# A change to a kernel

A Trainium2 kernel in raw Bass. Each change is traced through the code before it is run; then its result is given, and at the end why.

## The inputs

From the reference program:

~~~python
D_MODEL = 1024
BATCH = 1
SEQ = 512
DEPTH = 1
SSD_EXPAND = 2
D_INNER = SSD_EXPAND * D_MODEL
SSD_HEAD_DIM = 64
SSD_HEADS = D_INNER // SSD_HEAD_DIM
SSD_GROUPS = 8
SSD_STATE = 128
SSD_CONV = 5
SSD_CHUNK = 128
CONV_DIM = D_INNER + 2 * SSD_GROUPS * SSD_STATE
ATTN_HEAD_DIM = 64
ATTN_Q_HEADS = D_MODEL // ATTN_HEAD_DIM
ATTN_KV_HEADS = 4
ATTN_WIDTH = ATTN_Q_HEADS * ATTN_HEAD_DIM
KV_WIDTH = ATTN_KV_HEADS * ATTN_HEAD_DIM
WINDOW = 128
BLOCK = 128
N_BUCKETS = 32
MAX_DISTANCE = 128
D_FF = 4 * D_MODEL
EPS = 1e-6
IN_SPLITS = (D_INNER, CONV_DIM, 2 * SSD_HEADS, ATTN_WIDTH, KV_WIDTH, KV_WIDTH, 2 * D_MODEL)
N_IN = sum(IN_SPLITS)
DEPTH_2 = 2
N_A_LAYERS = DEPTH_2 // 2
N_B_LAYERS = DEPTH_2 - N_A_LAYERS
CHUNK = 128
A_WIDTH = 2 * D_MODEL
A_GROUPS = 8
A_GROUP_CH = A_WIDTH // A_GROUPS
HEAD_DIM = 64
N_Q_HEADS = D_MODEL // HEAD_DIM
N_KV_HEADS = 4
Q_PER_KV = N_Q_HEADS // N_KV_HEADS
B_WIDTH = N_Q_HEADS * HEAD_DIM
KV_WIDTH_2 = N_KV_HEADS * HEAD_DIM
def setup_inputs(seed=0):
    out = dict(first_inputs(seed))
    for name, value in second_inputs(seed + 1).items():
        if name != "x":
            out[name + "_2"] = value
    return out
def setup_inputs(seed=0):
    import zlib
    import numpy as np
    out = dict(_drawn_inputs(seed))
    spreads = {}
    factors = {'attn_sink': 8.0, 'a_ln_g_2': 3.626, 'a_ln_b_2': 8.0}
    for name, (base, spread) in spreads.items():
        noise = np.random.default_rng([zlib.crc32(name.encode()), seed]).standard_normal(out[name].shape)
        drawn = base * np.exp(spread * noise) if base else spread * noise
        out[name] = __import__('jax').numpy.asarray(drawn.astype(out[name].dtype))
    for name, factor in factors.items():
        out[name] = (out[name] * factor).astype(out[name].dtype)
    return out
~~~

## The kernel

This version passes the check below. Parts that the changes do not touch are left out, as marked.

~~~python
from contextlib import ExitStack
import math
import numpy as np
import concourse.bass as bass
from concourse import mybir
F32 = mybir.dt.float32
FR = mybir.dt.float32r
ALU = mybir.AluOpType
ACT = mybir.ActivationFunctionType
AX = mybir.AxisListType
P = 128
TOK = 512
NT = TOK // P
DM = 1024
KT = DM // P
# ... lines 16 to 19 left out
HP = 64
GW = R * HP
NH = G * R
NQ = 16
EPS = 1e-6
NEG = -1.0e30
P_X0, P_Z, P_KV, P_SSD, P_QG, P_GA, P_AO, P_WO = 0, 2, 12, 13, 17, 21, 23, 25
P_MLP, P_V, P_UZ, P_A2O, P_KV2, P_QZ, P_BO, NPAN = 27, 43, 47, 55, 59, 60, 64, 66
O_X0, O_Z, O_KV, O_SSD, O_QG, O_GA, O_AO, O_WO = 0, 2, 12, 13, 15, 19, 21, 23
O_MLP, O_V, O_UZ, O_A2O, O_KV2, O_QZ, O_BO = 25, 37, 41, 49, 51, 52, 56
# ... lines 30 to 37 left out
C_ID, C_U, C_L, C_SLOPE = 0, 128, 256, 384
NCONST = 400
class Chain:
    def __init__(self, eng, sem):
        self.eng, self.sem, self.n, self.i, self.n0, self.per = eng, sem, 0, None, 0, 0
# ... lines 43 to 58 left out
def two_blocks(nc, d, out):
    ctx = ExitStack()
    with ctx:
        map_start = (nc.sbuf_base + 31) // 32 * 32
        def at(name, offset, shape, dt=F32):
            return nc.alloc_sbuf_tensor_at(name, shape, dt, offset=map_start + offset)
        def sem(name):
            return ctx.enter_context(nc.semaphore(name))
        KB = 1024
        A0, B0, W0, RAW0, X0, R0, C0 = 0, 32 * KB, 96 * KB, 128 * KB, 144 * KB, 160 * KB, 198 * KB
# ... lines 69 to 83 left out
        small = at("small", c_at + 4 * KB + 512, [P, 80])
        ssq = at("ssq", c_at + 5 * KB - 192, [P, NT * G])
        assert c_at + 5 * KB - 192 + 128 <= 212863
        ident = const[:, C_ID:C_ID + P]
# ... lines 88 to 115 left out
        sq_t = at("sq_t", B0 + 62 * KB, [P, GW])
        u_raw = at("u_raw", R0 + 16 * KB, [P, 4, TOK])
        u_acc = at("u_acc", R0 + 24 * KB, [P, 4, TOK])
# ... lines 119 to 125 stand in the diff
        k_ll1 = [at("k_ll1a", B0 + 42 * KB, [P, TOK], FR), at("k_ll1b", B0 + 9 * KB, [P, TOK], FR)]
        q_hl0 = at("q_hl0", R0 + 30 * KB, [P, 4, TOK], FR)
        q_hl1 = [at("q_hl1a", B0 + 32 * KB, [P, 4, TOK], FR), at("q_hl1b", B0 + 1 * KB, [P, 4, TOK], FR)]
        mix = at("mix", R0, [P, NT, DM])
        o1 = at("o1", X0, [P, NT, DM])
# ... lines 131 to 140 stand in the diff
        o_lo = [at(f"o_lo{k}", B0 + o * KB, [P, TOK], FR) for k, o in enumerate((28, 48, 50, 52))]
        ga = at("ga", B0 + 32 * KB, [P, NT, DM])
        gt = at("gt", B0 + 54 * KB, [P, 4, NCOL])
        bgate = at("bgate", B0 + 62 * KB, [P, NCOL])
        o2 = at("o2", B0 + 32 * KB, [P, NT, DM])
        b_hi = at("b_hi", B0, [P, KT, TOK], FR)
        b_lo = at("b_lo", B0 + 16 * KB, [P, KT, TOK], FR)
# ... lines 148 to 163 left out
        class Spare:
            def __init__(self, name, hi, lo):
                self.tiles_hi = [at(f"{name}_hi{k}", o, [P, NCOL], FR) for k, o in enumerate(hi)]
                self.tiles_lo = [at(f"{name}_lo{k}", o, [P, NCOL], FR) for k, o in enumerate(lo)]
            def hi(self, k):
                return self.tiles_hi[k][:, :]
            def lo(self, k):
# ... lines 171 to 175 left out
        mb = [ctx.enter_context(nc.psum_tensor(f"main{m}", [P, 512], F32)) for m in range(4)]
        ab = [ctx.enter_context(nc.psum_tensor(f"aux{m}", [P, 512], F32)) for m in range(4)]
# ... lines 178 to 184 left out
        def one_up(count):
            return count + 1
# ... lines 187 to 193 left out
        def make_hi(eng, p, k, first=False):
# ... lines 195 to 198 left out
            eng.activation(w_hi[:, k, :], raw[:, k, :], ACT.Copy).then_inc(hi_done, 1)
        def make_lo(eng, p, k):
            eng.wait_ge(hi_done, p * 8 + k + 1)
            eng.tensor_tensor(w_lo[:, k, :], raw[:, k, :], w_hi[:, k, :].bitcast(F32),
                              ALU.subtract).then_inc(lo_done, 1)
        def spare_hi(eng, spare, p, k):
            if k % 2 == 0:
                eng.wait_ge(raw_landed[k // 2], (p + 1) * 16)
            eng.activation(spare.hi(k), raw[:, k, :], ACT.Copy).then_inc(hi_done, 1)
        def spare_lo(eng, spare, p, k):
# ... lines 209 to 211 left out
            eng.tensor_tensor(spare.lo(k), raw[:, k, :], spare.hi(k).bitcast(F32), ALU.subtract).then_inc(lo_done, 1)
        def next_hi(eng, p, k):
# ... lines 214 to 216 left out
            eng.activation(w_hi[:, k, :], raw[:, k, :], ACT.Copy).then_inc(hi_done, 1)
        def main_step(eng, p, k, act_hi, act_lo, feature_major, og, first=True, last=True, free_wait=True,
                      before=None, after=None):
            eng.wait_ge(lo_done, p * 8 + k + 1)
            for m in range(4):
                if first and k == 0 and free_wait:
                    eng.wait_ge(bank_free, (og - 1) * 4 + m + 1)
                if before is not None:
                    before(m)
                c = slice(m * P, m * P + P)
                if feature_major:
                    passes = [(w_hi[:, k, c], act_hi), (w_hi[:, k, c], act_lo), (w_lo[:, k, c], act_hi)]
                else:
                    passes = [(act_hi[:, c], w_hi[:, k, :]), (act_hi[:, c], w_lo[:, k, :]), (act_lo[:, c], w_hi[:, k, :])]
                for n, (lhs, rhs) in enumerate(passes):
                    mm = eng.matmul(mb[m][:, :], lhs, rhs, start=(first and k == 0 and n == 0),
                                    stop=(last and k == KT - 1 and n == 2))
                if m == 3:
                    mm.then_inc(step_done, 1)
                elif last and k == KT - 1:
                    mm.then_inc(bank_full, 1)
                if after is not None:
                    after(m)
        def part_step(eng, p, k, act_hi, act_lo, feature_major, og, part, first=True, last=True, spare=None):
# ... lines 241 to 276 left out
        class NormOperand:
            def __init__(self, name, src, outs, tiles=KT, src_col=0, banks=(0, 1)):
                self.src, self.outs, self.tiles, self.src_col = src, outs, tiles, src_col
                self.banks = [ab[b] if isinstance(b, int) else b for b in banks]
                self.turned, self.hi, self.ready = sem(name + "_turned"), sem(name + "_hi"), sem(name + "_ready")
            def pe(self, eng, ks=None, norm=None):
                for k in ks if ks is not None else range(self.tiles):
                    nb = len(self.banks)
# ... lines 285 to 305 left out
        class HalfOperand:
            def __init__(self, name, src, outs):
                self.src, self.outs = src, outs
                self.turned, self.hi, self.ready = sem(name + "_turned"), sem(name + "_hi"), sem(name + "_ready")
            def bank(self, i):
                return ab[i % 4]
            def at(self, i):
                return i % KT, slice(i // KT * 2 * P, i // KT * 2 * P + 2 * P)
# ... lines 314 to 338 left out
        class RowNorm:
            def __init__(self, i, dst, junk_t, s, scaled=0):
                self.i, self.dst, self.junk, self.s, self.scaled = i, dst, junk_t, s, scaled
# ... lines 342 to 381 left out
        class Residual:
            def __init__(self, i, pan, og, gain_row, s, out_panels=2, home=fb):
                self.i, self.p, self.og, self.gain_row, self.s, self.np, self.fb = i, pan, og, gain_row, s, out_panels, home
# ... lines 385 to 396 left out
            def act_sq(self, eng, n, og=None, ms=range(NT)):
                og = self.og + n if og is None else og
                for m in ms:
# ... lines 400 to 403 left out
                    eng.activation(junk_q[:, :], self.fb[:, m, n * NCOL:(n + 1) * NCOL], ACT.Square,
                                   accum_out=small[:, self.s + i:self.s + i + 1]).then_inc(res_sq, 1)
            def act_sq_bank(self, eng, m, og, p):
# ... lines 407 to 409 left out
                eng.activation(junk_q[:, :], mb[m][:, :], ACT.Square,
                               accum_out=small[:, self.s + i:self.s + i + 1]).then_inc(res_sq, 1)
# ... lines 412 to 478 left out
        def pe_turn(eng, g, part, half):
            bank = part % 2
            if not (isinstance(g, int) and g == 0 and part < 2):
                eng.wait_ge(aux_free[bank], g * 5 + part // 2)
            eng.wait_ge(silu_done, g * 4 + (part + 1 if isinstance(g, int) and g == 0 else (1, 4, 4, 4)[part]))
# ... lines 484 to 509 left out
        def pe_off(eng, g, i, half):
# ... lines 511 to 514 left out
            for n in (2 * i, 2 * i + 1):
                c, dr = OFF[n]
                h = c - 1 if dr == 0 else 2 - c
# ... lines 518 to 531 stand in the diff
            def span(self, c):
                lo = max(c - 1, 0)
                hi = min(c + (1 if self.w == 384 else 0), NT - 1)
                return lo, hi - lo + 1, (lo - (c - 1)) * P
            def act_take_kv(self, eng, p, og):
                for m in range(4):
                    wait_full(eng, p, og, m)
                    dst = kt_sb[:, m, :] if m < 2 else vt_sb[:, m - 2, :]
                    eng.activation(dst, mb[m][:, :], ACT.Copy).then_inc(bank_free, 1)
            def pe_turn_v(self, eng, og):
                for j in range(2):
                    eng.wait_ge(bank_free, og * 4 + 3 + j)
# ... lines 544 to 554 stand in the diff
                    rows = slice(half * HP, half * HP + HP)
                    for to in (half, 1 - half):
                        eng.activation(self.k_hh[half][to * HP:to * HP + HP, :],
                                       kt_sb[rows, bass.ds(j, 1), :].rearrange("p o n -> p (o n)"), ACT.Copy).then_inc(k_hi, 1)
            def dve_take_k(self, eng, j):
                for half in range(2):
                    rows = slice(half * HP, half * HP + HP)
                    eng.wait_ge(k_hi, j * 4 + (self.b * 4 + 2 * half + 2))
                    for to in (half, 1 - half):
                        eng.tensor_tensor(self.k_ll[half][to * HP:to * HP + HP, :], kt_sb[rows, bass.ds(j, 1), :].rearrange("p o n -> p (o n)"),
                                          self.k_hh[half][rows, :].bitcast(F32), ALU.subtract).then_inc(k_lo, 1)
            def act_take_q(self, eng, j, p, og, ms):
                for m in ms:
                    wait_full(eng, p, og, m)
                    for half in range(2):
                        rows = slice(half * HP, half * HP + HP)
                        eng.activation(self.q_hl[half][rows, m, :], mb[m][rows, :], ACT.Copy, scale=self.q_scale(j, half * 4 + m)).then_inc(q_hi, 1)
            def dve_take_q(self, eng, j, ms):
                for m in ms:
                    for half in range(2):
                        rows, other = slice(half * HP, half * HP + HP), slice(HP - half * HP, 2 * HP - half * HP)
                        eng.wait_ge(q_hi, j * 8 + (self.b * 8 + 2 * m + half + 1))
                        lo = eng.scalar_tensor_tensor(self.q_hl[half][other, m, :], mb[m][rows, :], self.q_scale(j, half * 4 + m),
                                                      self.q_hl[half][rows, m, :].bitcast(F32), ALU.mult, ALU.subtract)
                    lo.then_inc(bank_free, 1)
            def pe_logits(self, eng, j, t, c, og):
                half, r = t // 4, t % 4
                if t < 4 and c == 0:
                    eng.wait_ge(bank_free, og * 4 + (t + 1))
# ... lines 584 to 638 stand in the diff
                                             bias[:, off:off + nb * P], scale, self.minus_sink(j, t), ALU.add, ALU.min,
                                             small[:, ng:ng + 1]).then_inc(biased, 1)
            def slope(self, j, t):
                return 2.0 ** (-8.0 * (j * 8 + t + 1) / NQ)
# ... lines 643 to 646 left out
            def dve_minus_sink(self, eng, ch):
                ch(eng.tensor_scalar(ssq[:, self.b * 8:self.b * 8 + NQ], par[:, PC[self.sink]:PC[self.sink] + NQ], -1.0, None, ALU.mult))
            def sink_col(self, j, t):
                return par[:, bass.ds(j * 8 + PC[self.sink] + t, 1)]
            def act_exp(self, eng, j, t, cs):
                q = j * 8 + (self.b * 8 + t)
                ng = 28 + 4 * (t % 2)
# ... lines 654 to 664 stand in the diff
                    eng.activation(small[:, 44 + 4 * (t % 2):48 + 4 * (t % 2)], small[:, ng:ng + NT], ACT.Exp,
# ... lines 666 to 679 stand in the diff
                for c in cs:
                    n = j * 32 + (self.b * 32 + t * 4 + c)
                    lo, nb, off = self.span(c)
                    eng.wait_ge(p_turned, n + 1)
                    if not (t == 0 and c < 2):
# ... lines 685 to 707 stand in the diff
                    self.dve_logits(eng, j, 0)
                    self.dve_take_q(eng, j, [1])
                    self.dve_take_q(eng, j, [2, 3])
                    return
                self.dve_logits(eng, j, 0, [0, 1])
                if op is not None:
                    op.dve(eng, [2])
                self.dve_take_q(eng, j, [1])
                if op is not None:
                    op.dve(eng, [3])
                self.dve_take_q(eng, j, [2])
                self.dve_logits(eng, j, 0, [2, 3])
# ... lines 720 to 733 stand in the diff
        op_mix = NormOperand("op_mix", mix, [to_a(half_k)])
        res1 = Residual(0, P_WO, O_WO, "post_mix", 4, 1)
        norm1 = RowNorm(1, fb, junk, 12, 1)
# ... lines 737 to 873 left out
        def o_at(k):
            return (o_hi[:, k, :], o_lo[k][:, :]) if k < 4 else (a_hi[:, k, :], a_lo[:, k, :])
# ... lines 876 to 881 left out
        f_act, f_sq, f_ready = sem("f_act"), sem("f_sq"), sem("f_ready")
# ... lines 883 to 885 left out
        sp_full, sp_y = sem("sp_full"), sem("sp_y")
        yt_turned, yt_hi, yt_ready = sem("yt_turned"), sem("yt_hi"), sem("yt_ready")
        dist_landed = sem("dist_landed")
        z_tanh, z_gate = sem("z_tanh"), sem("z_gate")
        stored = sem("stored")
        def ao(k):
            return a_hi[:, k, :], a_lo[:, k, :]
# ... lines 893 to 905 left out
        def gate_bias(j):
            v = d["b_gate"][bass.ds(j * NCOL, NCOL)]
            return bass.AP(v.tensor, v.offset, [[0, P], [1, NCOL]])
        block = ctx.enter_context(nc.Block())
        @block.sync
        def _(sp):
            for m in range(NT):
# ... lines 913 to 919 stand in the diff
                    sp.wait_ge(lo_done, (p - 1) * 8 + 2 * q + 2)
                    load_quarter(sp, p, q)
# ... lines 922 to 926 left out
        def _(pool):
# ... lines 928 to 936 left out
            pool.tensor_tensor(wdt_lo[:, :, :], wdt_raw[:, :, :], wdt_hi[:, :, :].bitcast(F32), ALU.subtract).then_inc(dt_w_lo, 1)
# ... lines 938 to 940 left out
            def ssd_pool(gp, half):
# ... lines 942 to 949 left out
                for s in range(12):
# ... lines 951 to 954 left out
                    if isinstance(gp, int):
                        if half == 0 and s == 3:
                            pool.wait_ge(y_ms, 1)
                            f = ssq[:, 0:NORMED * NT]
                            pool.tensor_tensor(f, f, minus_half.broadcast_to((P, NORMED * NT)), ALU.pow).then_inc(y_rs, 1)
# ... lines 960 to 971 left out
            pool.tensor_tensor(f, f, minus_half.broadcast_to((P, (G - NORMED) * NT)), ALU.pow).then_inc(y_rs, 1)
# ... lines 973 to 985 left out
            pool.tensor_tensor(v, v, minus_half.broadcast_to((P, NT)), ALU.pow).then_inc(v_rs, 1)
# ... lines 987 to 996 left out
        def _(act):
# ... lines 998 to 1014 left out
            act.activation(wdt_hi[:, :, :], wdt_raw[:, :, :], ACT.Copy).then_inc(dt_w_hi, 1)
# ... lines 1016 to 1023 left out
            act.activation(dt_t[:, :], ab[2][0:64, :], ACT.Copy).then_inc(dt_act, 1)
            act.wait_ge(dt_dve, 1)
            act.activation(sp_t[2][:, :, :], sp_t[1][:, :, :], ACT.Exp, scale=-1.0).then_inc(dt_act, 1)
            act.activation(sp_t[7][:, 0, :], col("a_log", 0, 64), ACT.Exp).then_inc(dt_act, 1)
            hi(1, range(0, 5))
            act.wait_ge(dt_pe, 3)
            act.activation(cs_sb[:, :, :].rearrange("p c h -> p (c h)"), ab[1][:, 0:256], ACT.Copy).then_inc(dt_act, 1)
            act.wait_ge(dt_act, 4)
            act.activation(e_cs[:, :, :], cs_sb[:, :, :], ACT.Exp).then_inc(dt_act, 1)
            tot = ab[0][:, 0:256].rearrange("p (c h) -> p c h", h=64)
            for step in range(2):
                for dr in range(2):
                    c = 1 + step if dr == 0 else 2 - step
                    act.activation(dec[:, step, dr, :], tot[:, c, dr * NH:(dr + 1) * NH], ACT.Exp).then_inc(dt_act, 1)
            hi(1, range(5, KT))
            act.wait_ge(dt_dve, 3)
            act.activation(e_st[:, :, :], sp_t[6][:, :, :], ACT.Exp).then_inc(dt_act, 1)
            def take_x(p):
                for m in range(4):
                    wait_full(act, p, p, m)
                    act.activation(u_raw[:, m, :], mb[m][:, :], ACT.Copy).then_inc(bank_free, 1)
            def centre(g, taken, pair):
                two = TILES[2 * pair:2 * pair + 2]
                act.wait_ge(bank_free, taken + (max(two) + 1))
                for m in two:
                    act.activation(u_acc[:, m, :], u_raw[:, m, :], ACT.Identity, bias=par[:, bass.ds(g * 4 + (PC["conv_b"] + m), 1)],
                                   scale=par[:, bass.ds(g * 20 + (PC["conv_w"] + m * 5 + 2), 1)]).then_inc(centred, 1)
# ... lines 1051 to 1346 left out
        def _(pe):
            def panel(p, og, operand, feature_major, ready=None, first=True, last=True, free_wait=True, aux=None, k_off=0):
                for k in range(KT):
                    if ready is not None:
                        pe.wait_ge(*ready(k))
                    h, l = operand(k + k_off)
                    main_step(pe, p, k, h, l, feature_major, og, first, last, free_wait)
                    if aux is not None:
                        aux(k)
# ... lines 1356 to 1398 left out
            def dt_under(k):
# ... lines 1400 to 1411 left out
                elif k == 6:
# ... lines 1413 to 1417 left out
                    pe.matmul(ab[3][0:NQ, :], rel_lhs[:, :], rel_hot[:, :], start=True, stop=True).then_inc(rel_pe, 1)
            panel(0, 0, ao, True, free_wait=False, aux=dt_under)
# ... lines 1420 to 1463 left out
            for n in range(2):
                for kp in range(2):
                    def under(k, n=n, kp=kp):
                        if n == 0 and 8 * kp + k + 2 < 16:
                            y_turn(8 * kp + k + 2)
                        if n == 1 and kp == 0 and k == 1:
                            att1.pe_turn_v(pe, O_KV)
                    panel(P_SSD + 2 * n + kp, O_SSD + n, fo, False, ready=lambda k, kp=kp: (op_y.ready, 8 * kp + k + 1),
                          first=(kp == 0), last=(kp == 1), k_off=8 * kp, aux=under)
            def query_panel(p, og, operand, after, under=None, last_head=None):
                for k in range(4):
# ... lines 1475 to 1480 stand in the diff
                    under()
                for m in range(4):
                    for k in range(4, KT):
                        h, l = operand(k)
                        pe.wait_ge(lo_done, p * 8 + k + 1)
                        c = slice(m * P, m * P + P)
                        for n, (lhs, rhs) in enumerate(((w_hi[:, k, c], h), (w_hi[:, k, c], l), (w_lo[:, k, c], h))):
                            mm = pe.matmul(mb[m][:, :], lhs, rhs, start=False, stop=(k == KT - 1 and n == 2))
                        if m == 3:
                            mm.then_inc(step_done, 1)
                        elif k == KT - 1:
                            mm.then_inc(bank_full, 1)
                    after(m)
            def heads(att, op, j, p, og):
                for t in range(KT):
                    def before(m):
# ... lines 1497 to 1504 stand in the diff
                    main_step(pe, p + 1, t, h, l, False, og + 1, before=before, after=after)
# ... lines 1506 to 1522 stand in the diff
            def turn_mix(k):
                if k == 3:
                    pe.wait_ge(ao_mul, 4)
                if k >= 3 and k < 7:
                    op_mix.pe(pe, [k - 3])
            panel(P_AO + 1, O_AO + 1, bo, False, aux=turn_mix)
# ... lines 1529 to 1554 left out
            def gmlp_under(j):
                def aux(k):
                    if k == 0:
                        pe.wait_ge(v_norm, j * NT + NT)
                        pe.wait_ge(ws_masked, j + 1)
                        pe.wait_ge(yt_ready, one_up(j * 4))
                        pe.wait_ge(sp_y, one_up(j * 4))
                    for c in MIX_AT.get(k, ()):
# ... lines 1563 to 1565 left out
                        x.then_inc(sp_full, 1)
                    for t in TURN_AT.get(k, ()):
                        if t == 0:
                            pe.wait_ge(sp_y, one_up(j * 4 + 4))
                        if t >= 2:
                            pe.wait_ge(yt_ready, one_up(j * 4 + t - 1))
                        for c in range(NT):
                            x = pe.transpose(ab[t % 2][:, c * P:c * P + P], sz2[:, c, t * P:t * P + P], ident)
                        x.then_inc(yt_turned, 1)
# ... lines 1575 to 1592 left out
            heads(att2, ao, 0, P_QZ, O_QZ)
            def turn_first_o2():
                pe.wait_ge(z_gate, one_up(NT))
                op_o2.pe(pe, [0, 1])
            def under_q1(m):
                if m < 2:
# ... lines 1599 to 1613 stand in the diff
                    pe.wait_ge(z_gate, one_up(2 * NT))
                    op_o2.pe(pe, [4, 5])
                elif k == 3:
                    op_o2.pe(pe, [6, 7])
            tail_panel(P_BO + 1, O_BO + 1, o_at)
        @block.vector
        def _(dve):
# ... lines 1621 to 1645 left out
            dve.tensor_tensor(t[6], ab[0][:, 0:256].rearrange("p (c h) -> p c h", h=64), cs_sb[:, :, :], ALU.subtract).then_inc(dt_dve, 1)
            dve.tensor_tensor(pick[:, :], ident[:, 0:64], ident[:, 64:P], ALU.add).then_inc(dt_dve, 1)
            dve.wait_ge(dt_act, 11)
            dve.tensor_tensor(cs_hl[64:P, :], ab[2][0:64, :], cs_hl[0:64, :].bitcast(F32), ALU.subtract).then_inc(dt_dve, 1)
            dve.tensor_scalar(cs_sb[:, :, :], cs_sb[:, :, :], -1.0, None, ALU.mult).then_inc(dt_dve, 1)
            dve.wait_ge(rel_pe, 1)
            dve.tensor_copy(rel_row[:, :], ab[3][0:NQ, :]).then_inc(rel_dve, 1)
# ... lines 1653 to 1694 left out
            def ssd_group(gp, half):
                g = gp * 2 + half
                last = isinstance(gp, int) and half == 1
                def weigh(r):
                    dve.wait_ge(decay_done, g * 4 + r + 1)
                    dve.tensor_tensor(dmat[r][:, :, :], cb_m[:, :, :], dmat[r][:, 1:2, :].broadcast_to((P, 2, TOK)), ALU.mult).then_inc(t_done, 1)
# ... lines 1701 to 1790 left out
                    wait_full(dve, P_SSD + 2 * n + 1, O_SSD + n, m)
                    dve.tensor_copy(mix[:, m, n * NCOL:(n + 1) * NCOL], mb[m][:, :]).then_inc(bank_free, 1)
            dve.wait_ge(bank_free, 4 * (O_SSD + 2))
# ... lines 1794 to 1799 stand in the diff
                att1.dve_query(dve, ch, j)
                att1.dve_heads(dve, ch, j)
                dve.wait_ge(bg_landed, j * 16 + 16)
# ... lines 1803 to 1809 stand in the diff
                    y = mix[:, m, bass.ds(j * NCOL, NCOL)]
                    ch(dve.scalar_tensor_tensor(y, gt[:, m, :], 1.0, y, ALU.add, ALU.mult))
            for n in range(2):
                dve.wait_ge(bg_landed, 16 * (3 + n))
                for m in range(NT):
                    wait_full(dve, P_GA + n, O_GA + n, m)
# ... lines 1816 to 1835 left out
            for h in range(2):
                base, ob = P_MLP + 8 * h, O_MLP + 6 * h
                with dve.Fori(0, 4) as i:
# ... lines 1839 to 1841 left out
                    for m in range(4):
                        dve.wait_ge(f_act, i * 4 + (16 * h + m + 1))
                        tile = bass.ds(i * 4 + m, 1)
                        dve.tensor_tensor(f_lo[:, tile, :].rearrange("p o t -> p (o t)"), relu[:, m, :],
                                          f_hi[:, tile, :].rearrange("p o t -> p (o t)").bitcast(F32), ALU.subtract).then_inc(f_ready, 1)
# ... lines 1847 to 1855 left out
            dve.tensor_scalar(small[:, 16:20], s4[0], -1.0 / DI, None, ALU.mult).then_inc(v_mean, 1)
# ... lines 1857 to 1861 left out
            def v_norm_cols(c0):
                c = bass.ds(c0, NCOL)
                for m in range(NT):
                    part = vv[:, m, c]
                    ch.count(dve.scalar_tensor_tensor(part, part, small[:, 16 + m:17 + m], ln_g[:, c], ALU.add, ALU.mult))
                for m in range(NT):
                    ch.wait(NT - 1 - m)
                    part = vv[:, m, c]
                    dve.scalar_tensor_tensor(part, part, small[:, 60 + m:61 + m], ln_b[:, c], ALU.mult, ALU.add).then_inc(v_norm, 1)
# ... lines 1871 to 1873 left out
            def spatial(j):
                dve.wait_ge(sp_full, one_up(j * 4))
                dve.tensor_tensor(ws_cur[:, :, :], wsT[:, bass.ds(j * 2, 2), :], mask_u.unsqueeze(1).broadcast_to((P, 2, P)), ALU.mult).then_inc(ws_masked, 1)
                for c in range(NT):
                    dve.wait_ge(sp_full, one_up(j * 4 + c + 1))
# ... lines 1879 to 1882 left out
                    dve.tensor_tensor(sz2[:, c, :], sz2[:, c, :], gu[:, c, :], ALU.mult).then_inc(sp_y, 1)
            def y_lo(j):
                for k in range(4):
                    dve.wait_ge(yt_hi, j * 4 + k + 1)
                    dve.tensor_tensor(y_dst(j, k, 1), ab[k % 2][:, :], y_dst(j, k, 0).bitcast(F32), ALU.subtract).then_inc(yt_ready, 1)
# ... lines 1888 to 1894 left out
                spatial(j)
                y_lo(j)
            res3.dve_take(dve, 0)
# ... lines 1898 to 1903 stand in the diff
                if j:
                    op_o2.dve(dve, [0, 1])
                att2.dve_query(dve, ch, j, op_o2 if j else None)
                att2.dve_heads(dve, ch, j)
# ... lines 1908 to 1914 stand in the diff
                    ch(dve.scalar_tensor_tensor(gt[:, m, :], gt[:, m, :], 1.0, zt[:, m, :], ALU.add, ALU.mult))
                    o = o2[:, m, j * NCOL:(j + 1) * NCOL]
                    dve.tensor_tensor(o, o, gt[:, m, :], ALU.mult).then_inc(z_gate, 1)
            op_o2.dve(dve, range(4, KT))
# ... lines 1919 to 2037 left out
~~~

## The check

Each version is built for the chip and then run in the instruction-level simulator with its race detector on. The run must end, and the outputs must be finite and agree with the reference within bounds. A version can fail by a data race, a semaphore race, a deadlock, NaN or inf, wrong values, a read of memory that it has not written, or a refusal by the build. The simulator fills memory that was never written with NaN and refuses most reads of bytes that still belong to an earlier tile. The race detector takes semaphore waits and drains, with what follows from them, as order. Queue order serves between TensorE's matmuls and transposes, except in the row-tile case below; on another engine it does not order a compute instruction's write after an earlier compute instruction's read, whatever the distance. It also counts as data races, when nothing orders them, two engines on one PSUM bank and 32-partition quadrant, reads included; two matmuls from different row tiles of one tiling mode into one bank and quadrant; and two Pool instructions in which different Q7 cores both read or both write the same 16 partitions, the cores being counted from each operand's start partition. A wait on an engine's compute instruction covers its earlier compute instructions. Most reads of SBUF or PSUM bytes last written under another tensor's name are refused, padding included.

## Change 1, to the kernel above

~~~diff
--- before.py
+++ after.py
@@ -119,7 +119,7 @@
         off_t = at("off_t", R0 + 36 * KB, [P, 2, GW])
         kt_sb = at("kt_sb", R0 + 16 * KB, [P, 2, TOK])
         vt_sb = at("vt_sb", R0 + 20 * KB, [P, 2, TOK])
-        v_sb = at("v_sb", R0 + 24 * KB, [P, NT, 256])
+        v_hl = at("v_hl", R0 + 20 * KB, [P, 4, NT, P], FR)
         k_hh0 = at("k_hh0", R0 + 28 * KB, [P, TOK], FR)
         k_ll0 = at("k_ll0", B0 + 30 * KB, [P, TOK], FR)
         k_hh1 = [at("k_hh1a", B0 + 40 * KB, [P, TOK], FR), at("k_hh1b", B0 + 62 * KB, [P, TOK], FR)]
@@ -131,10 +131,9 @@
         bias8 = at("bias8", B0, [P, 8, 384])
         dist = at("dist", B0, [P, 256])
         lg = [at("lg0", B0 + 12 * KB, [P, NT, 384]), at("lg1", B0 + 24 * KB, [P, NT, 384])]
-        pr = [at("pr0", B0 + 18 * KB, [P, NT, 384]), at("pr1", B0 + 48 * KB, [P, NT, 384])]
-        pt = [at("pt0", R0 + 20 * KB, [P, 384]), at("pt1", R0 + 22 * KB, [P, 384])]
+        pt = [at(f"pt{i}", B0 + 18 * KB + 1536 * i, [P, 384], FR) for i in range(4)]
         lg2 = [at("lg2a", B0 + 12 * KB, [P, NT, 256]), at("lg2b", B0 + 20 * KB, [P, NT, 256])]
-        pr2 = [at("pr2a", B0 + 16 * KB, [P, NT, 256]), at("pr2b", B0 + 24 * KB, [P, NT, 256])]
+        pt2 = [at(f"pt2{i}", B0 + (16 + i) * KB, [P, 256], FR) for i in range(4)]
         zt = at("zt", R0, [P, NT, NCOL])
         fb4 = at("fb4", B0 + 8 * KB, [P, NT, DM])
         o_hi = at("o_hi", R0 + 8 * KB, [P, 4, TOK], FR)
@@ -518,14 +517,15 @@
                 x = eng.matmul(ab[2 + bank][:, (n % 2) * GW:(n % 2) * GW + GW], c_st[:, c * P:c * P + P], hst[:, h, dr, :],
                                start=True, stop=True)
             x.then_inc(off_full, 1)
-        v_turned, v_in = sem("v_turned"), sem("v_in")
+        v_turned, v_hi, v_in = sem("v_turned"), sem("v_hi"), sem("v_in")
         k_hi, k_lo, q_hi = sem("k_hi"), sem("k_lo"), sem("q_hi")
         logits, biased = sem("logits"), sem("biased")
         exp_done, sink_exp, den_done = sem("exp_done"), sem("sink_exp"), sem("den_done")
-        p_turned, p_in, values, att_out = sem("p_turned"), sem("p_in"), sem("values"), sem("att_out")
+        p_turned, p_in, p_rest = sem("p_turned"), sem("p_in"), sem("p_rest")
+        values, att_out = sem("values"), sem("att_out")
         class Attention:
-            def __init__(self, i, width, o, sink, lg, pr):
-                self.lg, self.pr = lg, pr
+            def __init__(self, i, width, o, sink, lg, pt):
+                self.lg, self.p_hi, self.p_lo = lg, pt[0:2], pt[2:4]
                 self.b, self.w, self.o, self.sink = 2 * i, width, o, sink
                 self.k_hh, self.k_ll = (k_hh0, k_hh1[i]), (k_ll0, k_ll1[i])
                 self.q_hl = (q_hl0, q_hl1[i])
@@ -544,11 +544,17 @@
                     for c in range(NT):
                         t = eng.transpose(ab[j][:, c * P:c * P + P], vt_sb[:, j, c * P:c * P + P], ident)
                     t.then_inc(v_turned, 1)
+            def turned_v(self, j):
+                return ab[j][:, :].rearrange("p (c h n) -> p h c n", c=NT, h=2)
             def act_v(self, eng):
+                eng.wait_ge(v_turned, self.b + 2)
                 for j in range(2):
-                    eng.wait_ge(v_turned, self.b + j + 1)
-                    eng.activation(v_sb[:, :, j * P:j * P + P], ab[j][:, :].rearrange("p (c n) -> p c n", c=NT),
-                                   ACT.Copy).then_inc(v_in, 1)
+                    eng.activation(v_hl[:, 2 * j:2 * j + 2, :, 0:HP], self.turned_v(j), ACT.Copy).then_inc(v_hi, 1)
+            def dve_v(self, eng):
+                for j in range(2):
+                    eng.wait_ge(v_hi, self.b + j + 1)
+                    eng.tensor_tensor(v_hl[:, 2 * j:2 * j + 2, :, HP:P], self.turned_v(j),
+                                      v_hl[:, 2 * j:2 * j + 2, :, 0:HP].bitcast(F32), ALU.subtract).then_inc(v_in, 1)
             def act_take_k(self, eng, j):
                 eng.wait_ge(logits, one_up(j * 32 + self.b * 32))
                 for half in range(2):
@@ -584,55 +590,81 @@
                 if t == 0 and c == 0:
                     eng.wait_ge(k_lo, j * 4 + (self.b * 4 + 4))
                 n = j * 32 + (self.b * 32 + t * 4 + c)
-                if t == 0 and self.w == 384:
+                before = j * 32 + self.b * 32
+                if t > 0:
+                    eng.wait_ge(biased, one_up(n))
+                elif self.w == 384:
                     if c == 0:
-                        eng.wait_ge(biased, one_up(j * 32 + self.b * 32))
-                        eng.wait_ge(p_in, one_up(j * 32 + self.b * 32))
+                        eng.wait_ge(biased, one_up(before))
+                        eng.wait_ge(p_rest, one_up(before))
                         eng.wait_ge(att_out, one_up(j * 8 + self.b * 8))
-                elif c >= 2 or t > 0:
+                elif c >= 2:
                     eng.wait_ge(biased, one_up(n - 1))
                 else:
-                    eng.wait_ge(biased, one_up(j * 32 + self.b * 32))
+                    eng.wait_ge(biased, one_up(before))
+                    eng.wait_ge(p_rest, one_up(before))
                 bank = self.logit_bank(t, c)
                 lo, nb, off = self.span(c)
                 q, keys = self.q_hl[half][:, r, c * P:c * P + P], slice(lo * P, (lo + nb) * P)
                 eng.matmul(bank[:, 0:nb * P], q, self.k_hh[half][:, keys], start=True, stop=False)
                 eng.matmul(bank[:, 0:nb * P], q, self.k_ll[half][:, keys], start=False, stop=True).then_inc(logits, 1)
             def logit_bank(self, t, c):
-                return ab[c if t == 0 and self.w == 384 else c % 2]
-            def turned_bank(self, t, c):
-                return ab[1 if t == 7 and c % 2 else 2]
+                if t == 0:
+                    return ab[c if self.w == 384 else c % 2]
+                return ab[0]
+            def turned_bank(self, c):
+                return ab[1 + c % 2]
             def pe_turn_p(self, eng, j, t, c):
                 n = j * 32 + (self.b * 32 + t * 4 + c)
                 lo, nb, off = self.span(c)
                 eng.wait_ge(exp_done, one_up(n + 1))
-                eng.wait_ge(p_in, one_up(n - 1 if t == 7 and c else n))
+                eng.wait_ge(p_rest, one_up(j * 32 + self.b * 32 if t == 0 and c < 2 else n - 1))
+                if t == 0 and c == 0:
+                    eng.wait_ge(biased, one_up(n + 4))
                 for b in range(nb):
-                    x = eng.transpose(self.turned_bank(t, c)[:, b * P:b * P + P], self.pr[t % 2][:, c, off + b * P:off + b * P + P], ident)
+                    x = eng.transpose(self.turned_bank(c)[:, b * P:b * P + P], self.lg[t % 2][:, c, off + b * P:off + b * P + P], ident)
                 x.then_inc(p_turned, 1)
             def pe_values(self, eng, j, t, c):
                 half = t // 4
                 n = j * 32 + (self.b * 32 + t * 4 + c)
                 lo, nb, off = self.span(c)
+                if t == 0 and c == 0:
+                    eng.wait_ge(v_in, self.b + 2)
                 if c == 0:
-                    if t == 0:
-                        eng.wait_ge(v_in, self.b + 2)
                     eng.wait_ge(att_out, one_up(j * 8 + (self.b * 8 + t)))
                 eng.wait_ge(p_in, one_up(n + 1))
+                head = bass.ds(j * 2 + half, 1)
+                out = ab[3][:, c * HP:c * HP + HP]
                 for b in range(nb):
-                    x = eng.matmul(ab[3][:, c * HP:c * HP + HP], pt[c % 2][:, b * P:b * P + P],
-                                   v_sb[:, lo + b, bass.ds(j * P + half * HP, HP)],
-                                   start=(b == 0), stop=(b == nb - 1))
+                    for part in range(2):
+                        eng.matmul(out, self.p_hi[c % 2][:, b * P:b * P + P],
+                                   v_hl[:, head, lo + b, part * HP:part * HP + HP].rearrange("p o n -> p (o n)"),
+                                   start=(b == 0 and part == 0), stop=False)
+                eng.wait_ge(p_rest, one_up(n + 1))
+                for b in range(nb):
+                    x = eng.matmul(out, self.p_lo[c % 2][:, b * P:b * P + P],
+                                   v_hl[:, head, lo + b, 0:HP].rearrange("p o n -> p (o n)"), start=False, stop=(b == nb - 1))
                 x.then_inc(values, 1)
+            def pe_last_before(self, eng, j):
+                return lambda m: self.pe_turn_p(eng, j, 7, m)
+            def pe_last_after(self, eng, j):
+                def after(m):
+                    if m:
+                        self.pe_values(eng, j, 7, m - 1)
+                    else:
+                        self.pe_values(eng, j, 6, 3)
+                return after
             def dve_logits(self, eng, j, t, cs=range(NT)):
                 for c in cs:
                     n = j * 32 + (self.b * 32 + t * 4 + c)
                     lo, nb, off = self.span(c)
                     eng.wait_ge(logits, one_up(n + 1))
-                    if c == 0:
-                        eng.wait_ge(exp_done, one_up(j * 32 + (self.b * 32 + max(t - 1, 0) * 4)))
-                        if t >= 2:
-                            eng.wait_ge(sink_exp, j * 8 + (self.b * 8 + t - 1))
+                    before = j * 32 + self.b * 32
+                    if t >= 2:
+                        eng.wait_ge(p_turned, before + (t - 2) * 4 + c + 1)
+                        eng.wait_ge(sink_exp, j * 8 + (self.b * 8 + t - 1))
+                    elif before:
+                        eng.wait_ge(p_turned, before)
                     ng = 28 + 4 * (t % 2) + c
                     bias, scale = (bias8[:, t], -1.0) if self.w == 384 else (dist, self.slope(j, t))
                     eng.tensor_tensor_reduce(self.lg[t % 2][:, c, off:off + nb * P], self.logit_bank(t, c)[:, 0:nb * P],
@@ -654,11 +686,10 @@
                 sm = 36 + 4 * (t % 2)
                 if 0 in cs:
                     eng.wait_ge(den_done, one_up(j * 8 + (self.b * 8 + max(t - 1, 0))))
-                    eng.wait_ge(values, one_up(j * 32 + (self.b * 32 + max(t - 1, 0) * 4)))
                 for c in cs:
                     lo, nb, off = self.span(c)
                     eng.wait_ge(biased, one_up(j * 32 + (self.b * 32 + t * 4 + c + 1)))
-                    eng.activation(self.pr[t % 2][:, c, off:off + nb * P], self.lg[t % 2][:, c, off:off + nb * P], ACT.Exp,
+                    eng.activation(self.lg[t % 2][:, c, off:off + nb * P], self.lg[t % 2][:, c, off:off + nb * P], ACT.Exp,
                                    bias=small[:, ng + c:ng + c + 1], scale=-1.0,
                                    accum_out=small[:, sm + c:sm + c + 1]).then_inc(exp_done, 1)
                 if NT - 1 in cs:
@@ -666,14 +697,10 @@
                                    bias=self.sink_col(j, t)).then_inc(sink_exp, 1)
             def act_heads(self, eng, j, p):
                 for t in range(8):
-                    if t:
-                        self.act_turned(eng, j, t - 1, [0, 1])
-                    self.act_exp(eng, j, t, [0, 1])
-                    if t:
-                        self.act_turned(eng, j, t - 1, [2])
-                    self.act_exp(eng, j, t, [2, 3])
-                    if t:
-                        self.act_turned(eng, j, t - 1, [3])
+                    for c in range(NT):
+                        if t:
+                            self.act_turned(eng, j, t - 1, [c])
+                        self.act_exp(eng, j, t, [c])
                     make_hi(eng, p, t)
                 self.act_turned(eng, j, 7)
             def act_turned(self, eng, j, t, cs=range(NT)):
@@ -685,23 +712,30 @@
                         eng.wait_ge(values, one_up(n - 1))
                     else:
                         eng.wait_ge(values, one_up(j * 32 + self.b * 32))
-                    eng.activation(pt[c % 2][:, 0:nb * P], self.turned_bank(t, c)[:, 0:nb * P], ACT.Copy).then_inc(p_in, 1)
+                    eng.activation(self.p_hi[c % 2][:, 0:nb * P], self.turned_bank(c)[:, 0:nb * P], ACT.Copy).then_inc(p_in, 1)
+            def dve_rest(self, eng, j, t, c):
+                n = j * 32 + (self.b * 32 + t * 4 + c)
+                lo, nb, off = self.span(c)
+                eng.wait_ge(p_in, one_up(n + 1))
+                eng.tensor_tensor(self.p_lo[c % 2][:, 0:nb * P], self.turned_bank(c)[:, 0:nb * P],
+                                  self.p_hi[c % 2][:, 0:nb * P].bitcast(F32), ALU.subtract).then_inc(p_rest, 1)
+            def per_den(self, t):
+                return 24 if t % 2 else 56
             def dve_den(self, eng, ch, j, t):
                 q = j * 8 + (self.b * 8 + t)
                 sm, es = small[:, 36 + 4 * (t % 2):40 + 4 * (t % 2)], small[:, 44 + 4 * (t % 2):48 + 4 * (t % 2)]
-                dn, rc = small[:, 52:56], small[:, 56:60]
+                dn, rc = small[:, 52:56], small[:, self.per_den(t):self.per_den(t) + 4]
                 eng.wait_ge(sink_exp, q + 1)
                 eng.wait_ge(exp_done, one_up(j * 32 + (self.b * 32 + t * 4 + 4)))
                 eng.tensor_tensor(dn, sm, es, ALU.add).then_inc(den_done, 1)
                 eng.wait_ge(den_done, one_up(q + 1))
                 ch(eng.reciprocal(rc, dn))
             def dve_out(self, eng, j, t):
-                q = j * 8 + (self.b * 8 + t)
+                rc = self.per_den(t)
                 eng.wait_ge(values, one_up(j * 32 + (self.b * 32 + t * 4 + 4)))
                 o = self.o[:, :, bass.ds(j * 512 + t * HP, HP)]
                 eng.tensor_tensor(o, ab[3][:, 0:NT * HP].rearrange("p (c n) -> p c n", c=NT),
-                                  small[:, 56:60].unsqueeze(2).broadcast_to((P, NT, HP)), ALU.mult).then_inc(att_out, 1)
-                eng.wait_ge(att_out, one_up(q + 1))
+                                  small[:, rc:rc + NT].unsqueeze(2).broadcast_to((P, NT, HP)), ALU.mult).then_inc(att_out, 1)
             def dve_query(self, eng, ch, j, op=None):
                 self.dve_take_q(eng, j, [0])
                 if self.w == 384:
@@ -720,14 +754,22 @@
                 self.dve_take_q(eng, j, [3])
             def dve_heads(self, eng, ch, j):
                 for t in range(8):
-                    if t:
-                        self.dve_den(eng, ch, j, t - 1)
-                    if t < 7:
-                        self.dve_logits(eng, j, t + 1)
-                    if t:
-                        self.dve_out(eng, j, t - 1)
-        att1 = Attention(0, 384, o1, "sink1", lg, pr)
-        att2 = Attention(1, 256, o2, "sink2", lg2, pr2)
+                    for c in range(NT):
+                        if t:
+                            self.dve_rest(eng, j, t - 1, c)
+                            if c == 0 and t >= 2:
+                                self.dve_out(eng, j, t - 2)
+                        if t < 7:
+                            self.dve_logits(eng, j, t + 1, [c])
+                        if t and c == 1:
+                            self.dve_den(eng, ch, j, t - 1)
+            def dve_last(self, eng, ch, j, c):
+                self.dve_rest(eng, j, 7, c)
+                if c == 0:
+                    self.dve_out(eng, j, 6)
+                    self.dve_den(eng, ch, j, 7)
+        att1 = Attention(0, 384, o1, "sink1", lg, pt)
+        att2 = Attention(1, 256, o2, "sink2", lg2, pt2)
         one = lambda k: 1.0
         half_k = lambda k: 0.5
         op_o1 = NormOperand("op_o1", o1, [to_b(one)])
@@ -913,7 +955,7 @@
                 sp.wait_ge(x_landed[m], 16)
             for q in range(4):
                 load_quarter(sp, 0, q)
-            for semaphore in (logits, biased, values, exp_done, den_done, p_in, att_out, f_ready, sp_y, yt_turned, yt_ready, z_gate, sp_full):
+            for semaphore in (logits, biased, values, exp_done, den_done, p_in, p_rest, att_out, f_ready, sp_y, yt_turned, yt_ready, z_gate, sp_full):
                 sp.sem_inc(semaphore, 1)
             with sp.Fori(1, NPAN) as p:
                 for q in range(4):
@@ -1475,6 +1517,8 @@
                     h, l = operand(k)
                     if k == 0 and last_head is not None:
                         main_step(pe, p, k, h, l, True, og, before=last_head[0], after=last_head[1])
+                    elif k == 1 and last_head is not None:
+                        main_step(pe, p, k, h, l, True, og, after=lambda m: last_head[2]() if m == 0 else None)
                     else:
                         main_step(pe, p, k, h, l, True, og)
                 if under is not None:
@@ -1497,8 +1541,10 @@
                         if t:
                             att.pe_turn_p(pe, j, t - 1, m)
                     def after(m):
-                        if t:
-                            att.pe_values(pe, j, t - 1, m)
+                        if t and m:
+                            att.pe_values(pe, j, t - 1, m - 1)
+                        elif t >= 2:
+                            att.pe_values(pe, j, t - 2, 3)
                         if t < 7:
                             att.pe_logits(pe, j, t + 1, m, og)
                     h, l = op(t)
@@ -1506,17 +1552,20 @@
             def first_logits(att, j, m, og):
                 for c in ({1: (0, 1, 2, 3)} if att is att1 else {1: (0, 1), 2: (2, 3)}).get(m, ()):
                     att.pe_logits(pe, j, 0, c, og)
-            def attention(att, op, j, p, og):
-                query_panel(p, og, op, lambda m: first_logits(att, j, m, og))
-                heads(att, op, j, p, og)
-                att.pe_turn_p(pe, j, 7, 0)
-                for c in range(NT):
-                    if c < 3:
-                        att.pe_turn_p(pe, j, 7, c + 1)
-                    att.pe_values(pe, j, 7, c)
-            with pe.Fori(0, 2) as j:
-                attention(att1, ao, j, j * 2 + P_QG, j * 2 + O_QG)
-            panel(P_GA, O_GA, ao, False)
+            def last_of(att, j):
+                return att.pe_last_before(pe, j), att.pe_last_after(pe, j), lambda: att.pe_values(pe, j, 7, 3)
+            query_panel(P_QG, O_QG, ao, lambda m: first_logits(att1, 0, m, O_QG))
+            heads(att1, ao, 0, P_QG, O_QG)
+            query_panel(P_QG + 2, O_QG + 2, ao, lambda m: first_logits(att1, 1, m, O_QG + 2), last_head=last_of(att1, 0))
+            heads(att1, ao, 1, P_QG + 2, O_QG + 2)
+            before, after, later = last_of(att1, 1)
+            for k in range(KT):
+                if k == 0:
+                    main_step(pe, P_GA, k, *ao(k), False, O_GA, before=before, after=after)
+                elif k == 1:
+                    main_step(pe, P_GA, k, *ao(k), False, O_GA, after=lambda m: later() if m == 0 else None)
+                else:
+                    main_step(pe, P_GA, k, *ao(k), False, O_GA)
             pe.wait_ge(att_out, one_up(NQ))
             panel(P_GA + 1, O_GA + 1, ao, False, aux=lambda k: op_o1.pe(pe, [2 * k, 2 * k + 1]) if k < 4 else None)
             panel(P_AO, O_AO, bo, False, ready=lambda k: (op_o1.ready, k + 1))
@@ -1599,15 +1648,17 @@
                     op_o2.pe(pe, [m + 2])
                 first_logits(att2, 1, m, O_QZ + 2)
             query_panel(P_QZ + 2, O_QZ + 2, ao, under_q1, under=turn_first_o2,
-                        last_head=(lambda m: att2.pe_turn_p(pe, 0, 7, m), lambda m: att2.pe_values(pe, 0, 7, m)))
+                        last_head=last_of(att2, 0))
             pe.wait_ge(op_o2.ready, 4)
             heads(att2, ao, 1, P_QZ + 2, O_QZ + 2)
+            before2, after2, later2 = last_of(att2, 1)
             for k in range(KT):
                 if k >= 4:
                     pe.wait_ge(op_o2.ready, k + 1)
                 if k == 0:
-                    main_step(pe, P_BO, k, *o_at(k), False, O_BO, before=lambda m: att2.pe_turn_p(pe, 1, 7, m),
-                              after=lambda m: att2.pe_values(pe, 1, 7, m))
+                    main_step(pe, P_BO, k, *o_at(k), False, O_BO, before=before2, after=after2)
+                elif k == 1:
+                    main_step(pe, P_BO, k, *o_at(k), False, O_BO, after=lambda m: later2() if m == 0 else None)
                 else:
                     main_step(pe, P_BO, k, *o_at(k), False, O_BO)
                 if k == 2:
@@ -1794,6 +1845,7 @@
             dve.wait_ge(step_done, 8 * P_QG)
             att1.dve_minus_sink(dve, ch)
             att2.dve_minus_sink(dve, ch)
+            att1.dve_v(dve)
             for j in range(2):
                 att1.dve_take_k(dve, j)
                 dve.wait_ge(bias_landed, j * 16 + 16)
@@ -1803,7 +1855,7 @@
                 for m in range(NT):
                     wait_full(dve, j * 2 + (P_QG + 1), j * 2 + (O_QG + 1), m)
                     dve.tensor_tensor(gt[:, m, :], mb[m][:, :], bgate[:, :], ALU.add).then_inc(bank_free, 1)
-                att1.dve_den(dve, ch, j, 7)
+                    att1.dve_last(dve, ch, j, m)
                 att1.dve_out(dve, j, 7)
                 for m in range(NT):
                     dve.wait_ge(g_tanh, j * 4 + m + 1)
@@ -1898,6 +1950,7 @@
             res3.dve_gain(dve, ch, 0)
             dve_turn(dve, ch, res3, norm3, op3, O_A2O + 1, P_A2O + 3)
             dve.wait_ge(step_done, 8 * P_KV2 + 8)
+            att2.dve_v(dve)
             dve.wait_ge(dist_landed, 16)
             for j in range(2):
                 att2.dve_take_k(dve, j)
@@ -1908,7 +1961,7 @@
                 for m in range(NT):
                     wait_full(dve, j * 2 + (P_QZ + 1), j * 2 + (O_QZ + 1), m)
                     dve.tensor_copy(zt[:, m, :], mb[m][:, :]).then_inc(bank_free, 1)
-                att2.dve_den(dve, ch, j, 7)
+                    att2.dve_last(dve, ch, j, m)
                 att2.dve_out(dve, j, 7)
                 for m in range(NT):
                     dve.wait_ge(z_tanh, j * 4 + m + 1)
~~~

### Trace

1. The diff, hunk by hunk.
- Tiles: `v_sb` becomes `v_hl` at R0+20 KB. `pr`, `pr2` and the old `pt` go; four FR tiles `pt` (B0+18 KB, 1536 B each) and four `pt2` (B0+16 KB, 1 KB each) come.
- Semaphores: `v_hi` and `p_rest` are new.
- V: `act_v` writes the hi halves, new `dve_v` the lo halves, from ab[0] and ab[1].
- PE: logits for t>0 use ab[0], turned P uses ab[1+c%2], values take three products into ab[3].
- DVE: `dve_logits` waits on `p_turned`; `dve_rest`, `per_den` (small 24 or 56) and `dve_last` are new; `dve_out` loses its wait.
- ACT: exp is in place in `lg`; `act_heads` goes one c at a time.
- SP adds one to `p_rest`.
- PE attention 1 is unrolled, with its last head under the next panel; attention 2 gets the same shape.
- DVE calls `dve_v` and `dve_last`.

2. Placement. `v_hl` is 4·4·128·4 = 8192 B, R0+20..28 KB, ending where `k_hh0` starts. It covers `vt_sb` (20..24). Can ACT overwrite V before PE has read it? `eng.wait_ge(v_turned, self.b + 2)` waits for both banks of transposes: 2 for attention 1, 4 for attention 2. Attention 1: lg0 12..18, pt 18..24, lg1 24..30, k_ll0 30..32 KB, bias8 0..12. Attention 2: lg2a 12..16, pt2 16..20, lg2b 20..24. Nothing overlaps; names pt0..pt3 and pt20..pt23 differ.

3. V indices and legality. ab[j] columns are c·128+h·64+n; `"p (c h n) -> p h c n"` gives [P,2,4,64], as does the target slice. Head `j*2+half` matches the old column `j*P+half*HP`. There are three free dims, with one PSUM and one SBUF input on VectorE. DVE reads ab[0] after `v_hi` 1 while ACT may read ab[1]: different banks. Could PE overwrite ab[0] or ab[1] before `dve_v` ends? The first logits wait for `k_lo` 4, incremented by DVE instructions after `dve_v`, and that wait covers earlier ones. For attention 2 the place of `pe_turn_v` is left out, but the same `k_lo` wait precedes its logits.

4. PE order in `heads`. t=1: turn(0,0), logits(2,0); turn(0,1), values(0,0), logits(2,1); turn(0,2), values(0,1), logits(2,2); turn(0,3), values(0,2), logits(2,3). t=2, m=0: turn(1,0), values(0,3), logits(3,0). t=7, m=3: turn(6,3), values(6,2). Next panel k=0: turn(7,0), values(6,3); turn(7,1), values(7,0); and so on to values(7,2) at m=3; k=1 m=0: values(7,3). All 32 are issued once, in order of n.

5. Bank ab[0]. Logits n>3 wait `biased, one_up(n)`, so every earlier bias read (0..n-1) is over. For n=4 that is all of head 0. ACT does not read ab[0] in the heads. Head 0 of attention 1 uses ab[0..3]; does a transpose hit an unread logit? `eng.wait_ge(biased, one_up(n + 4))` at t=0, c=0 covers all four. At j=1, c=0 waits for `p_rest` and `att_out` of the whole previous half, freeing ab[1], ab[2] and ab[3].

6. Banks ab[1] and ab[2]. Turn(n) waits `p_rest, one_up(n - 1)`, so rest 0..n-2 is done, and rest itself waited for ACT's `p_in`. Both readers of the bank are finished. ACT on n+1 and DVE on n use different banks.

7. Tiles p_hi and p_lo. ACT's write for n waits `values, one_up(n - 1)`, so values(n-2) is done; values(n-2) waited for `p_rest` of n-2, so DVE's read of p_hi is over too. DVE writes p_lo(n) after `p_in`(n), which inherits that order. PE reads p_lo after `p_rest, one_up(n + 1)`. The start flag clears ab[3]'s bits once per c, and each group ends before the next begins, which the Trainium skill's PSUM page allows.

8. `lg` and its small columns. DVE writes lg[t%2], column c, for t≥2 after `p_turned` reaches before+(t-2)·4+c+1: the transpose of (t-2,c) is done, and it waited for the exp. Column ng is also read by the sink activation; `sink_exp` ≥ t-1 covers head t-2. For t<2 at j=1, `p_turned` ≥ 32 does not cover the sink of head 7. Is it a race? `dve_den(…, 7)` has already waited `sink_exp, q + 1` on DVE. Closed.

9. Removed wait in `dve_out`. VectorE needs a wait for read-then-write and write-then-read. Slot 56 is read by out(t-2) and rewritten by den(t). Between them den(t-1) waits its own `den_done`, which covers out(t-2). For head 7, out(6) reads 56 and den(7) writes 24. In attention 2, `tensor_tensor(o, o, gt…)` reads what out(7) wrote. The `ch(...)` before it must wait, since `gt` is read next; that completion is later than out(7). Closed. Whether small[24:28] holds anything live elsewhere is left out.

10. sm and es. exp(t,0) waits for den 0..t-2 and later c follow on ACT, so columns 36+4·(t%2) are free. ACT iteration t needs den(t-2), from DVE iteration t-1, c=1, whose inputs come from ACT iteration t-1 or earlier. No cycle.

11. Middle trip t=3, DVE: rest(2,0) needs ACT turned(2,0), PE turn(2,0) and exp(2,0); out(1) needs values(1,3), issued at PE step 3 after m=0; logits(4,0) needs turn(2,0) and PE logits(4,0), which waits biased up to (3,3). Values(2,0) at m=1 waits `att_out` for out(1), already reached on DVE. Everything advances.

12. The last head under a panel. PE k=0 m=0 needs lo weights of the next panel and `bank_free`. `make_hi(eng, p, t)` sits in `act_heads` before `act_turned(…, 7)`; p must be the panel after the heads' one, since otherwise step t would wait on work behind its own turn. Weights are then ready. DVE frees mb[0], waits rest(7,0), which PE turn(7,0) feeds; out(6) needs values(6,3), after PE's m=0; then mb[1] is freed and m=1 starts. m=2 and m=3 repeat. out(7) needs values(7,3) at k=1, whose only new gate is `lo_done`. In attention 2, `turn_first_o2` follows k=3, and at the end k==2 follows k=1. No cycle.

13. Operand o2 banks. At j=1, DVE handles logits 0 and 1 before `op.dve` 2, so those transposes cannot share ab[0] and ab[1]; ab[2] and ab[3] remain. They are freed through `z_gate` after out(7), and `wait_ge(op_o2.ready, 4)` precedes the heads. op_o1 follows `att_out` 16.

14. Initial increments. Is the wait `exp_done` ≥ 2 met by two ACT increments without SP's, now that DVE's first `exp_done` wait is gone? ACT first waits `den_done` ≥ 1, and SP increments that after `exp_done`. For `p_in`, PE first waits `p_rest` and `att_out` ≥ 1, both after `p_in` on SP, and ACT's first `p_in` follows PE's transposes. DVE's first `p_rest` also comes later than PE's wait for 1. Closed.

15. Numbers. hi·hi + hi·lo + lo·hi drops only lo·lo, as the main panels do. In-place exp reads and writes the same elements.

16. No fault is found. The riskiest access is DVE's late read of the turned bank in `dve_rest` against PE's next transpose, closed by `eng.wait_ge(p_rest, one_up(... n - 1))`. What remains is unseen: the use of small[24:28] and the ACT call sites. The forecast is a pass.

Verdict before the run: it passes the check (chance of passing: 83 in 100).

### Result

The version passed the check. It also gave the right result on a Trainium2 chip.

## Why change 1 passed

A near version failed with a data race:

~~~text
PsumBankConflict: PSUM bank conflict (core 0): DVE READ(aux3) and the earlier PE WRITE(aux3) both use PSUM bank 7, partitions 0-31, and nothing orders them: the earlier instruction is PE instruction #2508 and engine DVE is only synchronized with PE instructions through #2493.
Prior Instruction I-6629 :  PE Matmult out=[dt.float32@aux3_set+64:[[512, 128], [1, 64]]] in=[dt.float32r@v_hl_104_set+256:[[2048, 128], [1, 64]], dt.float32r@pt3_123_set+256:[[384, 128], [1, 128]]] start_tensor_calc=False stop_tensor_calc=True tile_size=(128, 128) tile_position=(0, 0)  update:S[values]++1
[cut]
~~~

From that version to this one (the hunks that bear on the fault; 4 others are left out):

~~~diff
--- before.py
+++ after.py
@@ -631,5 +631,6 @@
                 if t == 0 and c == 0:
                     eng.wait_ge(v_in, self.b + 2)
-                eng.wait_ge(att_out, one_up(j * 32 + self.b * 32 if t == 0 else n - 3))
+                if c == 0:
+                    eng.wait_ge(att_out, one_up(j * 8 + (self.b * 8 + t)))
                 eng.wait_ge(p_in, one_up(n + 1))
                 head = bass.ds(j * 2 + half, 1)
@@ -730,10 +731,10 @@
                 eng.wait_ge(den_done, one_up(q + 1))
                 ch(eng.reciprocal(rc, dn))
-            def dve_out(self, eng, j, t, c):
-                n = j * 32 + (self.b * 32 + t * 4 + c)
-                rc = self.per_den(t) + c
-                eng.wait_ge(values, one_up(n + 1))
-                o = self.o[:, c, bass.ds(j * 512 + t * HP, HP)]
-                eng.tensor_scalar(o, ab[3][:, c * HP:c * HP + HP], small[:, rc:rc + 1], None, ALU.mult).then_inc(att_out, 1)
+            def dve_out(self, eng, j, t):
+                rc = self.per_den(t)
+                eng.wait_ge(values, one_up(j * 32 + (self.b * 32 + t * 4 + 4)))
+                o = self.o[:, :, bass.ds(j * 512 + t * HP, HP)]
+                eng.tensor_tensor(o, ab[3][:, 0:NT * HP].rearrange("p (c n) -> p c n", c=NT),
+                                  small[:, rc:rc + NT].unsqueeze(2).broadcast_to((P, NT, HP)), ALU.mult).then_inc(att_out, 1)
             def dve_query(self, eng, ch, j, op=None):
                 self.dve_take_q(eng, j, [0])
@@ -758,18 +759,14 @@
                             self.dve_rest(eng, j, t - 1, c)
                             if c == 0 and t >= 2:
-                                self.dve_out(eng, j, t - 2, 3)
+                                self.dve_out(eng, j, t - 2)
                         if t < 7:
                             self.dve_logits(eng, j, t + 1, [c])
-                        if t and c == 0:
+                        if t and c == 1:
                             self.dve_den(eng, ch, j, t - 1)
-                        elif t:
-                            self.dve_out(eng, j, t - 1, c - 1)
             def dve_last(self, eng, ch, j, c):
                 self.dve_rest(eng, j, 7, c)
                 if c == 0:
-                    self.dve_out(eng, j, 6, 3)
+                    self.dve_out(eng, j, 6)
                     self.dve_den(eng, ch, j, 7)
-                else:
-                    self.dve_out(eng, j, 7, c - 1)
         att1 = Attention(0, 384, o1, "sink1", lg, pt)
         att2 = Attention(1, 256, o2, "sink2", lg2, pt2)
~~~

The delicate place is `ab[3]`. All four columns c of a head's values land in that one PSUM bank, while DVE reads it in `dve_out`. The checker's rule, from the message and the PSUM page, is that two engines on one bank and quadrant need an order even at different columns.

Here `dve_out` waits for `one_up(j * 32 + (self.b * 32 + t * 4 + 4))`, all four groups of the head. The next head's first group waits, under `if c == 0`, for `att_out` at `one_up(j * 8 + (self.b * 8 + t))`, every earlier head's read. PE writes and DVE reads of aux3 therefore alternate by head.

The near version read one column at a time after `one_up(n + 1)`. Its PE wait, `one_up(j * 32 + self.b * 32 if t == 0 else n - 3)`, covered, for t > 0, the reads only up to the same column of the previous head, and for t == 0 only those of earlier halves; it never covered a read of the same head. The reported write is at aux3+64 with pt3+256 and v_hl+256: c = 1, last block, V head slice 0. The DVE read is likely `dve_out` for c = 0 of head 0. It followed `dve_logits` for (2,1). From that logits matmul, 3 transposes, 3 main matmuls and 9 value matmuls make 15, which is 2508 − 2493.

The trace in hindsight. The forecast was right. Step 11 came nearest the deciding order: "Values(2,0) at m=1 waits `att_out` for out(1)". It used this for progress only. Step 7 treated `ab[3]` for accumulation bits, and no step asked whether DVE's read of one column meets PE's write of another. Step 16 named the turned banks as riskiest, whereas the near version broke on aux3.

Step 9 ("must wait", of `ch`), step 12 (which panel `make_hi` gets) and step 13 (operand banks) rested on left-out lines. The pass shows no fault for the checker there, nor in the use of small[24:28], which step 16 left open.

To carry over. When an output in one PSUM bank is produced and drained in column pieces by two engines, check the order of every read against writes to the other columns of that bank, since a wait kept per column does not protect the bank.
